# A change to a kernel

A Trainium2 kernel in raw Bass. Each change is traced through the code before it is run; then its result is given, and at the end why.

## The inputs

From the reference program:

~~~python
D_MODEL = 2048
BATCH = 1
SEQ = 256
DEPTH = 2
N_EVEN = (DEPTH + 1) // 2
N_ODD = DEPTH // 2
A_HEAD_DIM = 64
A_HEADS = D_MODEL // 128
A_KV_HEADS = A_HEADS // 8
A_WIDTH = A_HEADS * A_HEAD_DIM
A_KV_WIDTH = A_KV_HEADS * A_HEAD_DIM
WINDOW = 128
A_BLOCK = 128
ROPE_THETA = 10000.0
B_HEAD_DIM = 128
B_HEADS = (D_MODEL // 2) // B_HEAD_DIM
B_WIDTH = B_HEADS * B_HEAD_DIM
B_CHUNK = 16
LB_FLOOR = 1e-30
C_HEAD_DIM = 128
C_HEADS = D_MODEL // C_HEAD_DIM
C_WIDTH = C_HEADS * C_HEAD_DIM
C_BLOCK = 128
EVEN_SPLITS = [A_WIDTH, A_KV_WIDTH, A_KV_WIDTH, A_WIDTH, B_WIDTH, B_WIDTH, B_WIDTH, B_WIDTH]
EVEN_IN = sum(EVEN_SPLITS)
EVEN_MIX = A_WIDTH + B_WIDTH
ODD_IN = 4 * C_WIDTH
EPS = 1e-6
DEPTH_2 = 1
CHUNK = 64
MIX_WIDTH = D_MODEL
SSD_HEAD_DIM = 64
SSD_INNER = MIX_WIDTH // 2
SSD_HEADS = SSD_INNER // SSD_HEAD_DIM
SSD_GROUPS = 2
SSD_STATE = 128
SSD_CONV = 4
SSD_CONV_DIM = SSD_INNER + 2 * SSD_GROUPS * SSD_STATE
FOX_HEAD_DIM = 64
Q_BLOCK = 128
PEER_HEADS = 8
def setup_inputs(seed=0):
    out = dict(first_inputs(seed))
    for name, value in second_inputs(seed + 1).items():
        if name != "x":
            out[name + "_2"] = value
    return out
def setup_inputs(seed=0):
    import zlib
    import numpy as np
    out = dict(_drawn_inputs(seed))
    spreads = {}
    factors = {'q_norm_a': 8.0,
     'k_norm_a': 8.0,
     'sinks_a': 27.459,
     'g_norm_b': 3.469,
     'ln_odd': 2.881,
     'conv_b_2': 2.722,
     'ssd_norm_w_2': 18.788,
     'ln2_w_2': 16.911,
     'lnf_w_2': 7.884,
     'ln1_w_2': 4.268}
    for name, (base, spread) in spreads.items():
        noise = np.random.default_rng([zlib.crc32(name.encode()), seed]).standard_normal(out[name].shape)
        drawn = base * np.exp(spread * noise) if base else spread * noise
        out[name] = __import__('jax').numpy.asarray(drawn.astype(out[name].dtype))
    for name, factor in factors.items():
        out[name] = (out[name] * factor).astype(out[name].dtype)
    return out
~~~

## The kernel

This version passes the check below. Parts that the changes do not touch are left out, as marked.

~~~python
from contextlib import ExitStack
import numpy as np
import concourse.bass as bass
from concourse import mybir
F32 = mybir.dt.float32
F32R = mybir.dt.float32r
U32 = mybir.dt.uint32
BF16 = mybir.dt.bfloat16
ALU = mybir.AluOpType
ACT = mybir.ActivationFunctionType
AX = mybir.AxisListType
P = 128
T = 256
MT = T // P
# ... lines 15 to 18 left out
NEG = -1e30
# ... lines 20 to 23 left out
S_HEADS, S_HD, S_STATE = 16, 64, 128
F_HEADS, F_HD = 16, 64
# ... lines 26 to 40 left out
V_LN = 0
# ... lines 42 to 89 left out
TWO_TILE = last_tile("odd_out") + 1
# ... lines 91 to 94 left out
C_ACT_LAG, C_DVE_LAG = 2, 3
G_TURN = 8 * TWO_TILE + 29
F_GATE = 8 * TWO_TILE + 31
# ... lines 98 to 103 stand in the diff
SCORES_OUT_AT = 8 * (Q_TILE + 1) + 6
TOP_FIRST = 8 * (Q_TILE + 1) + 7
ATTEND_STEPS = 16 + 3
# ... lines 107 to 111 left out
def step_at(place, first, every, steps):
    k, r = divmod(place - first, every)
    return k if r == 0 and 0 <= k < steps else None
# ... lines 115 to 127 left out
class Chain:
    def __init__(self, eng, sem):
        self.eng, self.sem, self.n = eng, sem, 0
    def link(self, ins):
        self.n += 1
        ins.then_inc(self.sem, 1)
        self.eng.wait_ge(self.sem, self.n)
def two_blocks(nc, a, out):
    ctx = ExitStack()
    with ctx:
        def sb(name, shape, dt=F32):
            return ctx.enter_context(nc.sbuf_tensor(name, shape, dt))
        def sem(name):
            return ctx.enter_context(nc.semaphore(name))
        with ExitStack() as layers:
# ... lines 143 to 147 left out
            RAW = layer_sb("RAW", [P, 4, 2048])
# ... lines 149 to 151 left out
        XR = sb("XR", [P, MT, D])
        with ExitStack() as rounded:
            def rounded_sb(name, n, dt=F32R):
                return rounded.enter_context(nc.sbuf_tensor(name, [P, n], dt))
            rounded_sb("BEFORE_MSR", 13 * 1024, F32)
# ... lines 157 to 165 stand in the diff
        RDIAG = sb("RDIAG", [P, MT, P])
        YB = sb("YB", [P, 2, T])
        ID = sb("ID", [P, P])
        LE = sb("LE", [P, P])
        GT = sb("GT", [P, P])
        ONES = sb("ONES", [P, P])
# ... lines 172 to 175 left out
        COLS = sb("COLS", [P, V_COLS])
        ROPE = sb("ROPE", [P, 2, MT, 32])
        BC = sb("BC", [P, 208])
        SM = sb("SM", [P, 160])
        DTF = sb("DTF", [P, 2, MT, 16])
        BX = sb("BX", [P, 256])
        AMB = sb("AMB", [P, 512])
        RS = sb("RS", [P, T])
        banks = ctx.enter_context(nc.psum_tensor("bank", [P, 8 * 512], F32))
# ... lines 185 to 195 stand in the diff
            s_dt s_e s_a s_conv s_xbc s_xt s_xd s_cb s_cbm s_ag s_seg s_ex s_l s_y s_yg s_sq s_ss s_lnrs s_rs
            k_in k_t k_c q_s q_sc tk_iota tk_idx tk_e tk_g ln_in
            u_row0 u_row1 u_row2 u_row3 u_row4 u_row5 v_row0 v_row1 v_row2 v_row3 v_row4 v_row5
            u_dot p_gelu p_coef p_diag v_used o_add
            """.split()
        s = {n: sem(n) for n in names}
# ... lines 202 to 217 left out
        B_KE = [WORK[:, 2048:2944], BIG[:, 4, 0:896]]
        LFL = [LFL0[:, :], LFL1[:, :]]
        B_QE = [WORK[:, 1024:2048], BIG[:, 2, :]]
# ... lines 221 to 226 stand in the diff
            return view.rearrange("p (b c) -> p b c", b=2)
        A_S, A_PROBS, A_PT = (two_slots(WORK[:, 2560:3328]), two_slots(WORK[:, 3328:4096]),
                              two_slots(even_spare[:, 2304:3072]))
# ... lines 230 to 253 left out
        def _(sp):
            def load_tile(r, i, parity, first):
                t = r["base"] + i
                w = a[r["w"]]
                src = w.rearrange("(k p) n -> p k n", p=P)
                for j in range(4):
                    if r["base"] > 0 or not first:
                        sp.wait_ge(s["wl_done"], 8 * (t - 1) + 2 * (j + 1))
                    dst = RAW[:, j, :].rearrange("p (k n) -> p k n", k=4)[:, :, 0:r["width"]]
                    c = bass.ds(r["c0"] + i * r["width"], r["width"])
                    if r["kind"] == "gate":
                        sp.dma_start(dst[:, :, 0:32], src[:, 4 * j:4 * j + 4, 2560:2592]).then_inc(s[f"w_gate{j}"], 16)
                        sp.dma_start(dst[:, :, 32:48], src[:, 4 * j:4 * j + 4, 5648:5664]).then_inc(s[f"w_full{j}"], 16)
                    else:
                        sp.dma_start(dst, src[:, 4 * j:4 * j + 4, c]).then_inc(s[f"w_full{j}"], 16)
            for m in range(MT):
                sp.dma_start(XR[:, m, :], a["x"][0].rearrange("(m p) d -> p m d", p=P)[:, m, :]).then_inc(s["x_in"], 16)
            for ph in PHASES:
                if ph == "peer_q":
                    sp.wait_ge(s["y_l"], 48)
# ... lines 274 to 292 left out
        def _(pool):
# ... lines 294 to 300 left out
            pool.sem_inc(s["masks"], 1)
# ... lines 302 to 348 left out
            pool.sem_inc(s["masks"], 1)
# ... lines 350 to 358 left out
            for u in range(2 * B_HEADS):
# ... lines 360 to 363 left out
                if u == 1:
                    pool.wait_ge(s["y_l"], 8)
                ex, ke = B_EX[u % 2].rearrange(levels, l=8), B_KE[u % 2].rearrange(levels, l=LEVELS)
                k = chan(7, h)[:, m * P:(m + 1) * P]
                kk = k.unsqueeze(1).broadcast_to([P, LEVELS, P])
# ... lines 369 to 373 left out
            pool.wait_ge(s["y_l"], 16)
            link(pool.memset(CM, 1.0))
            link(pool.memset(CN, 0.0))
            for d0 in (0, 256):
# ... lines 378 to 397 stand in the diff
                    rc = SM[:, 24 + 2 * (h % 2):26 + 2 * (h % 2)]
                    pr = probs[:, h % 2, :]
# ... lines 400 to 405 stand in the diff
            pool.tensor_copy(IOTA, iota_i).then_inc(s["tk_iota"], 1)
            for n in range(N_PICKS + V_LAG):
                if n < N_PICKS:
# ... lines 409 to 411 left out
                    if n < 4:
                        pool.wait_ge(s["wl_done"], 8 * (N_TILES - 1) + 2 * (n + 1))
                    if n == 4:
                        pool.wait_ge(s["ws_used"], 8 * N_TILES)
# ... lines 416 to 431 left out
        def _(act):
# ... lines 433 to 435 left out
            def leave(r, i, parity, t):
# ... lines 437 to 439 left out
                if kind == "silu":
                    act.wait_ge(s["t_scaled"], r["silu"] + i + 1)
                    x = BIG[:, r["dest"] + i, :]
                    act.activation(x, x, ACT.Silu).then_inc(s["tile_free"], 1)
                    return
                act.wait_ge(s["ws_used"], 8 * (t + 1))
                if kind == "gate":
                    act.activation(GATES_T, bank[2 * parity][0:48, 0:T], ACT.Copy).then_inc(s["tile_free"], 1)
# ... lines 448 to 450 left out
                for b in range(2):
                    ps = bank[2 * parity + b]
                    rstd = SM[:, 20 + b:21 + b]
                    w = r["width"]
                    ins = act.activation(BIG[:, r["dest"] + i, b * 512:b * 512 + w], ps[:, 0:w], ACT.Copy,
                                         scale=rstd if kind == "tok" else 1.0)
                ins.then_inc(s["tile_free"], 1)
            def gates_out():
                act.wait_ge(s["g_t"], 1)
                act.wait_ge(s["n_rstd"], NORMED.index("two_in") + 1)
                for b in range(2):
                    for d in range(2):
                        ins = act.activation(DTF[:, d, b, :], bank[5][:, 64 * b + 32 * d:64 * b + 32 * d + 16], ACT.Copy,
                                             scale=SM[:, 20 + b:21 + b])
                ins.then_inc(s["g_t"], 1)
            def split(r, i, parity, first):
                t = r["base"] + i
                w = r["width"]
                for sub in range(8):
# ... lines 470 to 481 left out
                    if r["base"] > 0 or not first or sub >= 4:
                        act.wait_ge(s["ws_used"], 8 * t + (sub - 3))
# ... lines 484 to 486 left out
                    act.activation(WH[:, sl:sl + 2, 0:w], raw[:, k0:k0 + 2, 0:w], ACT.Copy)\
                        .then_inc(s["wh_done"], 1)
# ... lines 489 to 517 left out
            def xt_out(n, i):
                for g in (2 * i, 2 * i + 1):
                    act.wait_ge(s["n_t"], 8 * n + g + 1)
                    for kk in range(2):
                        kt = 2 * g + kk
                        act.activation(XT[:, kt, :], bank[4 + g % 4][:, kk * T:(kk + 1) * T], ACT.Copy,
                                       scale=COLS[:, V_LN + 16 * n + kt:V_LN + 16 * n + kt + 1])\
# ... lines 525 to 531 left out
                act.wait_ge(s["tile_free"], NORM_AT[n] // 8)
                square_chunk(n, 3)
            def norm_high(n, first=0):
                for g in range(first, 8):
                    act.wait_ge(s["n_t"], 8 * n + g + 1)
                    for kk in range(2):
                        kt = 2 * g + kk
                        act.activation(HH[:, kt, :], bank[4 + g % 4][:, kk * T:(kk + 1) * T], ACT.Copy,
                                       scale=COLS[:, V_LN + 16 * n + kt:V_LN + 16 * n + kt + 1])\
# ... lines 541 to 556 left out
            def a_copy(g):
                act.wait_ge(s["qk_t"], g + 1)
                dst = qT[:, 2 * g:2 * g + 2, :] if g < 4 else kT[:, :, :]
                act.activation(dst, bank[4 + g % 4][:, :].rearrange("p (k t) -> p k t", k=2), ACT.Copy)\
                    .then_inc(s["qk_c"], 1)
            def attend_step(p, i, S, probs, pt, sinks):
                if i < 16:
# ... lines 564 to 571 left out
                    if sinks is not None:
                        act.activation(SM[:, 40 + 2 * (h % 2):42 + 2 * (h % 2)], nm, ACT.Exp,
                                       bias=sinks[:, h:h + 1])
# ... lines 575 to 606 left out
            def gates_step(i):
# ... lines 608 to 611 left out
                    act.wait_ge(s["tile_free"], 8 + c)
# ... lines 613 to 615 left out
                elif part == 1:
                    act.wait_ge(s["b_vec"], 6)
                    act.wait_ge(s["b_lsg"], c + 1)
                    for h in range(4 * c, 4 * c + 4):
                        act.activation(b_f[:, h * T:(h + 1) * T], B_TMP[h % 4], ACT.Exp,
                                       bias=SM[:, 76 + h:77 + h]).then_inc(s["b_kin"], 1)
                else:
# ... lines 623 to 627 left out
                    act.activation(x, x, ACT.Ln, bias=SM[:, 23:24]).then_inc(s["b_x"], 1)
# ... lines 629 to 633 left out
            def softplus(v, tmp, sem_in, sem_out):
# ... lines 635 to 637 left out
                act.activation(tmp, tmp, ACT.Ln, bias=SM[:, 23:24]).then_inc(sem_out, 1)
# ... lines 639 to 645 left out
            def scores_out(i):
                for m in range(MT):
                    act.wait_ge(s["q_s"], 2 * i + m + 1)
                    act.activation(SC[:, m, i * NW:(i + 1) * NW], bank[2 * ((Q_TILE + i) % 2) + m], ACT.Copy,
                                   scale=SM[:, 20 + m:21 + m])\
                        .then_inc(s["q_sc"], 1)
            def beside(place):
                if place == A_PREPARE:
                    act.wait_ge(s["masks"], 2)
                    act.activation(MSR[:, 1024:1152], MS[:, 6, :], ACT.Copy).then_inc(s["b_ms"], 1)
                    act.activation(MSR[:, 896:1024], GT[:, :], ACT.Copy).then_inc(s["b_ms"], 1)
                    act.activation(MSR[:, 1152:1280], LE[:, :], ACT.Copy).then_inc(s["b_ms"], 1)
                    act.wait_ge(s["b_ms"], 1)
                    act.activation(MSR[:, 0:896], MS.rearrange("p l i -> p (l i)"), ACT.Copy).then_inc(s["b_ms"], 1)
# ... lines 660 to 671 left out
                for n, phase_ in ((1, "even_out"), (2, "odd_out"), (3, "two_out")):
# ... lines 673 to 682 left out
                    if j is not None:
                        act.wait_ge(s["tile_free"], t0 + j + 1)
                        square_chunk(n, j)
                for n in range(3):
                    if place == RS_AT[n] + 2:
                        act.wait_ge(s["r_row"], n + 1)
                        act.activation(RS[:, :], bank[4][:, 0:T], ACT.Copy).then_inc(s["r_set"], 1)
# ... lines 690 to 703 left out
                i = step_at(place, A_FIRST + ACT_LAG, 2, ATTEND_STEPS)
                if i is not None:
                    attend_step("a_", i, A_S, A_PROBS, A_PT, BC[:, A_SINK:A_SINK + 16])
                i = step_at(place, F_FIRST + ACT_LAG, 2, ATTEND_STEPS)
                if i is not None:
                    attend_step("f_", i, F_S, F_PROBS, F_PT, None)
                if place == G_TURN + 1:
# ... lines 711 to 716 stand in the diff
                    softplus(SM[:, 64:96], S_TMP, s["s_dt"], s["s_e"])
                g = step_at(place, S_CONV + 5, 4, 3)
                if g is not None:
# ... lines 720 to 722 left out
                if place == KEYS_AT + 2:
                    for g in range(4):
                        act.wait_ge(s["k_t"], g + 1)
                        act.activation(KEYS_T[:, g * 512:(g + 1) * 512], bank[4 + g], ACT.Copy).then_inc(s["k_c"], 1)
                i = step_at(place, SCORES_OUT_AT, 8, 3)
                if i is not None:
# ... lines 729 to 733 left out
            act.activation(COLS[:, V_CW:V_COLS], bank[0][:, V_ROWS:V_ROWS + 48], ACT.Copy).then_inc(s["cols_set"], 1)
# ... lines 735 to 737 left out
            def decays(u):
                act.wait_ge(s["b_es"], u + 1)
                if u == 1:
                    act.wait_ge(s["y_l"], 4)
# ... lines 742 to 753 left out
            def head_rms(h):
# ... lines 755 to 758 left out
                act.activation(BRS, BRS, ACT.Exp, scale=-0.5).then_inc(s["b_rs"], 1)
            def cross(h):
# ... lines 761 to 763 left out
                act.activation(CX, bank[6][:, 0:P], ACT.Copy).then_inc(s["b_cx"], 1)
# ... lines 765 to 787 left out
            for g in range(4):
                act.wait_ge(s["y_ready"], 16 + 4 * (g + 1))
                act.activation(HH[:, 4 * g:4 * g + 4, :], BIG[:, g, :].rearrange("p (b t) -> p b t", t=T), ACT.Copy)\
                    .then_inc(s["y_h"], 4)
# ... lines 792 to 815 stand in the diff
                    group_squares(0)
# ... lines 817 to 823 stand in the diff
                act.wait_ge(s["s_ss"], g + 1)
                act.activation(S_RS[g], bank[6 + g][:, 0:T], ACT.Ln, bias=SM[:, 22:23], scale=1.0 / 512)\
                    .then_inc(s["s_lnrs"], 1)
            for g in range(2):
                act.wait_ge(s["s_lnrs"], g + 1)
                act.activation(S_RS[g], S_RS[g], ACT.Exp, scale=-0.5).then_inc(s["s_rs"], 1)
            for g in range(2):
                act.wait_ge(s["y_ready"], 44 + 4 * g)
                act.activation(HH[:, 4 * g:4 * g + 4, :], BIG[:, g, :].rearrange("p (b t) -> p b t", t=T), ACT.Copy)\
# ... lines 833 to 836 left out
            def gate_exp(m, i, pairs):
                act.wait_ge(s["tk_e"], 4 * m + i + pairs)
                cols = GATE[:, m * PICKS + 32 * i:m * PICKS + 32 * (i + pairs)]
                act.activation(cols, cols, ACT.Exp).then_inc(s["tk_g"], pairs)
# ... lines 841 to 844 left out
            def root(m):
                act.wait_ge(s["n_sum"], 4 + m)
                link(act.activation(SM[:, 18 + m:19 + m], SM[:, 16 + m:17 + m], ACT.Ln, bias=SM[:, 22:23], scale=1.0 / D))
                act.activation(SM[:, 20 + m:21 + m], SM[:, 18 + m:19 + m], ACT.Exp, scale=-0.5).then_inc(s["n_rstd"], 1)
# ... lines 849 to 882 left out
        def _(dve):
# ... lines 884 to 886 left out
            def leave(r, i, parity, t):
                if r["kind"] in ("chan", "silu", "scaled", "eighth"):
                    dve.wait_ge(s["r_set"], NORMED.index(r["phase"]) + 1)
                    dve.wait_ge(s["ws_used"], 8 * (t + 1))
                    rs = RS[:, :].unsqueeze(1).broadcast_to([P, 2, T])
                    for b in range(2):
                        dst = BIG[:, r["dest"] + i, b * 512:(b + 1) * 512].rearrange("p (c t) -> p c t", c=2)
                        ps = bank[2 * parity + b].rearrange("p (c t) -> p c t", c=2)
# ... lines 895 to 899 left out
                    ins.then_inc(s["t_scaled" if r["kind"] == "silu" else "tile_free"], 1)
# ... lines 901 to 903 left out
                dve.wait_ge(s["ws_used"], 8 * (t + 1))
# ... lines 905 to 907 left out
                ins.then_inc(s["tile_free"], 1)
# ... lines 909 to 994 left out
                    dve.wait_ge(s["tile_free"], 3)
# ... lines 996 to 1145 left out
            def c_gate(g):
                dve.wait_ge(s["tile_free"], ODD_TILE + 13 + g)
                dve.wait_ge(s["c_out"], 4 * (g + 1))
                dve.tensor_tensor(BIG[:, g, :], BIG[:, g, :], BIG[:, 12 + g, :], ALU.mult).then_inc(s["y_ready"], 4)
            two = "p (m h) -> p m h"
            s_dt, f_lf = SM[:, 64:96], SM[:, 96:128]
            def per_head(at):
# ... lines 1153 to 1158 stand in the diff
                    return COLS[:, V_CW + 12 * j + k:V_CW + 12 * j + k + 1]
                link(dve.tensor_scalar(y, x, tap(3), COLS[:, V_CB + k:V_CB + k + 1], ALU.mult, ALU.add))
                for back in (1, 2, 3):
# ... lines 1162 to 1193 left out
            def top_part(m, i, part):
                hs, ps = slice(2 * i, 2 * i + 2), slice(32 * i, 32 * i + 32)
# ... lines 1196 to 1217 left out
                if part == 7:
# ... lines 1219 to 1221 left out
                    dve.tensor_copy(PICK[:, m, ps], SEL[:, 0, ps]).then_inc(s["tk_idx"], 1)
            def decays_low(u):
                dve.wait_ge(s["b_lf"], u + 1)
                dve.tensor_tensor(LFL[u % 2], bank[4][:, (u % 2) * P:(u % 2 + 1) * P], LFT[:, u % 2, :].bitcast(F32),
                                  ALU.subtract).then_inc(s["b_ll"], 1)
            def beside(place):
# ... lines 1228 to 1254 left out
                step = step_at(place, A_PREPARE, 2, A_PREPARE_STEPS)
                if step is not None:
                    a_prepare(step)
                i = step_at(place, A_FIRST + DVE_LAG, 2, ATTEND_STEPS)
                if i is not None:
                    attend_step("a_", i, A_S, AMASK[:, :], float(A_HD) ** -0.5, BC[:, A_SINK:A_SINK + 16], a_leave)
                i = step_at(place, F_FIRST + DVE_LAG, 2, ATTEND_STEPS)
                if i is not None:
                    attend_step("f_", i, F_S, FMASK[:, :], 1.0, None, f_leave)
                if place == F_GATE:
                    dve.wait_ge(s["g_t"], 2)
                    link(dve.tensor_tensor(f_lf.rearrange(two, m=2), DTF[:, 1, :, :], per_head(F_FB), ALU.add))
                    dve.tensor_scalar(f_lf, f_lf, -1.0, None, ALU.mult).then_inc(s["f_v"], 1)
# ... lines 1268 to 1274 stand in the diff
                        .then_inc(s["s_dt"], 1)
                if place == S_GATE + 4:
                    dve.wait_ge(s["s_e"], 1)
                    link(dve.scalar_tensor_tensor(S_DT, s_dt, 0.0, S_TMP, ALU.max, ALU.add))
# ... lines 1279 to 1284 stand in the diff
                    convolve(k)
            link(dve.memset(SM[:, 22:23], EPS))
# ... lines 1287 to 1299 left out
            def masked(u):
# ... lines 1301 to 1310 left out
                dve.tensor_tensor(am, am, AMB[:, :], ALU.add).then_inc(s["b_am"], 1)
# ... lines 1312 to 1340 left out
            def c_low(g):
                dve.wait_ge(s["y_h"], 16 + 4 * (g + 1))
                dve.tensor_tensor(HL[:, 4 * g:4 * g + 4, :], BIG[:, g, :].rearrange("p (b t) -> p b t", t=T),
                                  HH[:, 4 * g:4 * g + 4, :].bitcast(F32), ALU.subtract).then_inc(s["y_l"], 4)
# ... lines 1345 to 1348 left out
            dve.wait_ge(s["tile_free"], last_tile("two_in") + 1)
            DT = S_DT
            XD = BIG[:, 14:16, :].rearrange("p a b -> p (a b)").rearrange("p (m h d) -> p m h d", m=2, h=16)
            for g in range(4):
                m, hh = g // 2, g % 2
                dve.wait_ge(s["s_xt"], g + 1)
                dve.tensor_tensor(XD[:, m, 8 * hh:8 * hh + 8, :],
# ... lines 1356 to 1362 stand in the diff
                dve.tensor_copy(CB[:, g, P:256], bank[2 + g][:, P:256])
                dve.tensor_tensor(CB[:, g, 256:384], bank[2 + g][:, 256:384], LE[:, :], ALU.mult)\
# ... lines 1365 to 1371 stand in the diff
                if i == 3:
                    y_low_eight(32, 8, BIG[:, 5:7, :])
                if i < S_HEADS:
                    h = i
                    dve.wait_ge(s["s_ex"], h + 1)
                    if h >= 2:
                        dve.wait_ge(s["s_y"], h - 1)
                    dve.tensor_tensor(sL[:, h % 2, :], sE[:, h % 2, :], CB[:, h // 8, :], ALU.mult)\
# ... lines 1380 to 1387 left out
            def ssd_low(g):
                dve.wait_ge(s["y_h"], 44 + 4 * g)
                dve.tensor_tensor(HL[:, 4 * g:4 * g + 4, :], BIG[:, g, :].rearrange("p (b t) -> p b t", t=T),
                                  HH[:, 4 * g:4 * g + 4, :].bitcast(F32), ALU.subtract).then_inc(s["y_l"], 4)
# ... lines 1392 to 1420 left out
            def scale(m, c0, c1):
# ... lines 1422 to 1476 left out
        def _(pe):
            def mm(dst, lhsT, rhs, start, stop):
                return pe.matmul(dst, lhsT, rhs, start=start, stop=stop, skip_group_check=True)
            inputs = {"even_in": ("n_l", 0), "even_out": ("y_l", 0), "odd_in": ("n_l", 16), "odd_out": ("y_l", 16),
                      "two_in": ("n_l", 32), "two_out": ("y_l", 40), "peer_q": ("n_l", 48)}
            def tile(r, i, parity, first):
# ... lines 1483 to 1485 left out
                for sub in range(8):
                    beside(8 * t + sub)
                    if sub == 0 and (r["base"] >= 2 or i >= 2):
                        pe.wait_ge(s["tile_free"], t - 1)
                    if sub == 0 and r["phase"] == "peer_q" and isinstance(i, int) and i >= 2:
                        pe.wait_ge(s["q_sc"], 2 * (i - 1))
                    if first and (r["base"] == 0 or RUNS[[x["base"] for x in RUNS].index(r["base"]) - 1]["phase"] != r["phase"]):
                        name, before = inputs[r["phase"]]
                        pe.wait_ge(s[name], before + min(2 * sub + 2, 48 - before if name == "y_l" else 16))
                    pe.wait_ge(s["wl_done"], 8 * t + sub + 1)
                    for kk in range(2):
# ... lines 1497 to 1499 left out
                        if toks:
                            for m in range(MT):
                                ms = slice(m * P, (m + 1) * P)
                                dst = bank[2 * parity + m][:, 0:w]
# ... lines 1504 to 1506 left out
                        elif r["kind"] == "gate":
                            dst = bank[2 * parity][0:w, 0:T]
# ... lines 1509 to 1511 left out
                        else:
                            for c in range(4):
                                cs = slice(c * P, (c + 1) * P)
                                dst = bank[2 * parity + c // 2][:, (c % 2) * T:(c % 2 + 1) * T]
# ... lines 1516 to 1518 left out
                    ins.then_inc(s["ws_used"], 1)
            def norm_t(n, groups):
                for g in groups:
# ... lines 1522 to 1525 left out
                    for kk in range(2):
                        for m in range(MT):
                            c0 = (2 * g + kk) * P
                            ins = pe.transpose(bank[4 + g % 4][:, kk * T + m * P:kk * T + (m + 1) * P],
                                               XR[:, m, c0:c0 + P], ID[:, :])
                    ins.then_inc(s["n_t"], 1)
            def phase(name):
                over_tiles(pe, name, tile)
                if not name.endswith("out") and name != "even_in":
                    pe.wait_ge(s["tile_free"], last_tile(name) + 1)
            q_t = BIG[:, 0:2, :].rearrange("p a b -> p (a b)")
# ... lines 1537 to 1543 stand in the diff
                for kk in range(2):
                    for m in range(MT):
                        if g < 4:
                            pair = 2 * g + kk
                            o = (pair // 4) * 1024 + m * 512 + (pair % 4) * P
                            src = q_t[:, o:o + P]
                        else:
                            src = kd[:, m, kk, :]
                        ins = pe.transpose(bank[4 + g % 4][:, kk * T + m * P:kk * T + (m + 1) * P], src, ID[:, :])
# ... lines 1553 to 1577 left out
            def a_score(h, ps):
# ... lines 1579 to 1582 left out
                mm(ps[:, 0:P], q[:, 0:P], k[:, 0:P], True, True)
                return mm(ps[:, P:384], q[:, P:T], k[:, 0:T], True, True)
            def a_value(h, m):
                o = m * 512 + P + 64 * (h // 8)
                return BIG[:, 2, o:o + 64]
# ... lines 1588 to 1602 stand in the diff
                o = m * 512 + (h % 8) * 64
                return BIG[:, 9 + h // 8, o:o + 64]
            def c_value(h, m):
                return BIG[:, 8 + h // 4, m * 512 + (h % 4) * P:m * 512 + (h % 4 + 1) * P]
            def stick_step(i):
                if i < C_HEADS:
                    h = i
                    ps = bank[4 + h % 2]
                    q, k = chan(0, h), chan(4, h)
                    if h == 0:
                        pe.wait_ge(s["tile_free"], ODD_TILE + 8)
# ... lines 1614 to 1616 left out
                    mm(ps[:, T:384], k[:, P:T], q[:, P:T], False, True).then_inc(s["c_z"], 1)
                if 1 <= i <= C_HEADS:
                    h = i - 1
                    ps = bank[4 + h % 2]
# ... lines 1621 to 1623 left out
                    mm(ps[:, P:T], NONES[:, :], sp_[:, T:384], False, True).then_inc(s["c_e"], 1)
                if i >= 3:
                    h = i - 3
                    pe.wait_ge(s["c_w"], h + 1)
                    if h % 4 == 0:
                        pe.wait_ge(s["tile_free"], ODD_TILE + 9 + h // 4)
# ... lines 1630 to 1641 left out
            def level_sums(u):
# ... lines 1643 to 1655 left out
                dst = bank[1].rearrange("p (a b) -> p a b", b=256) if m else bank[1] if u else bank[3]
                mm(dst, LFT[:, m, :], ends, True, False)
                mm(dst, LFL[m], ends, False, True).then_inc(s["b_es"], 1)
# ... lines 1659 to 1666 left out
            def scores(i):
                pe.wait_ge(s["k_c"], 4)
                pe.wait_ge(s["tile_free"], Q_TILE + i + 1)
                for m in range(MT):
                    ps = bank[2 * ((Q_TILE + i) % 2) + m]
# ... lines 1672 to 1675 left out
            def beside(place):
                for n in range(1, 4):
                    i = step_at(place, NORM_AT[n] - 21, 8, 3)
                    if i is not None:
                        pe.wait_ge(s["tile_free"], NORM_AT[n] // 8 - 3 + i)
                        norm_t(n, (2 * i, 2 * i + 1))
                    if place == NORM_AT[n] + 1:
                        pe.wait_ge(s["tile_free"], NORM_AT[n] // 8)
                        norm_t(n, (6, 7))
                for n in range(3):
                    if place == RS_AT[n]:
                        pe.wait_ge(s["masks"], 2)
# ... lines 1688 to 1697 left out
                if place == B_LEVELS:
                    pe.wait_ge(s["tile_free"], OUT_TILE - 1)
# ... lines 1700 to 1703 left out
                if i is not None:
                    scores(i)
                i = step_at(place, C_FIRST, 3, C_STEPS)
                if i is not None:
                    stick_step(i)
                if place == A_TURN:
                    pe.wait_ge(s["masks"], 2)
                    pe.wait_ge(s["aq_ready"], 3)
                    for g in range(4):
                        a_turn(g)
                if place == A_TURN + 1:
                    a_turn(4)
# ... lines 1716 to 1721 stand in the diff
                        ins = pe.transpose(bank[5][:, 64 * b:64 * b + 48], GATES_T[:, b * P:(b + 1) * P], ID[0:48, 0:48])
                    ins.then_inc(s["g_t"], 1)
                i = step_at(place, F_FIRST, 2, ATTEND_STEPS)
                if i is not None:
                    attend_step("f_", i, f_score, F_PROBS, F_PT, f_value, 32)
            pe.wait_ge(s["masks"], 1)
            pe.wait_ge(s["vec_in"], 16 * N_VEC)
            pe.transpose(bank[0][:, 0:V_ROWS], WORK[0:V_ROWS, 0:P], ID[0:V_ROWS, 0:V_ROWS])
            pe.transpose(bank[0][:, V_ROWS:V_ROWS + 48], WORK[0:48, P:2 * P], ID[0:48, 0:48]).then_inc(s["vec_t"], 1)
# ... lines 1731 to 1749 left out
            def products(u):
# ... lines 1751 to 1757 left out
                for l in range(8):
                    dst = bank[2 + l // 4][:, (l % 4) * P:(l % 4 + 1) * P]
# ... lines 1760 to 1769 left out
            def square_sums(h):
# ... lines 1771 to 1773 left out
                mm(bank[5 + 2 * (h % 2)][:, T:2 * T], ONES[:, :], BSQ, True, True).then_inc(s["b_ss"], 1)
# ... lines 1775 to 1793 left out
            for g in range(4):
# ... lines 1795 to 1797 left out
                for j in range(4):
                    k = 4 * hh + j
                    ins = pe.transpose(bank[g % 2][:, j * P:(j + 1) * P],
                                       XBC[:, k * T + m * P:k * T + (m + 1) * P], ID[:, :])
                ins.then_inc(s["s_xt"], 1)
            for g in range(2):
                B, C = XBC[:, (8 + g) * T:(9 + g) * T], XBC[:, (10 + g) * T:(11 + g) * T]
# ... lines 1805 to 1813 stand in the diff
                    ins = mm(bank[6 + g][:, 0:T], ONES[:, :], S_SQ[g][:, j * T:(j + 1) * T], j == 0, j == 3)
                ins.then_inc(s["s_ss"], 1)
            for i in range(S_HEADS + 1):
                if i == 14:
# ... lines 1818 to 1832 stand in the diff
                    pe.wait_ge(s["s_l"], h + 1)
                    if j >= 2:
                        pe.wait_ge(s["s_yg"], j - 1)
                    o = bank[j % 2][64 * (h % 2):64 * (h % 2) + 64, :]
                    mm(o[:, 0:T], XD[:, 0, h, :], sL[:, h % 2, 0:T], True, False)
                    mm(o[:, P:T], XD[:, 1, h, :], sL[:, h % 2, T:384], False, True).then_inc(s["s_y"], 1)
# ... lines 1839 to 1878 left out
~~~

## The check

Each version is built for the chip and then run in the instruction-level simulator with its race detector on. The run must end, and the outputs must be finite and agree with the reference within bounds. A version can fail by a data race, a semaphore race, a deadlock, NaN or inf, wrong values, a read of memory that it has not written, or a refusal by the build. The simulator fills memory that was never written with NaN and refuses most reads of bytes that still belong to an earlier tile.

## Change 1, to the kernel above

~~~diff
--- before.py
+++ after.py
@@ -98,6 +98,7 @@
 F_FIRST = 8 * TWO_TILE + 47
 S_GATE = 8 * TWO_TILE + 70
 S_CONV = 8 * TWO_TILE + 78
+S_ROWS = 8 * TWO_TILE + 90
 Q_TILE = last_tile("two_out") + 1
 KEYS_AT = 8 * (Q_TILE + 1)
 SCORES_AT = 8 * (Q_TILE + 1) + 1
@@ -157,9 +158,14 @@
             MSR = rounded_sb("MSR", 1280)
             rounded_sb("BEFORE_LFT", 1024, F32)
             LFT2 = rounded_sb("LFT2", 2 * P)
-            rounded_sb("BEFORE_LFL0", 512 + 2944, F32)
+            rounded_sb("BEFORE_ROWS", 512, F32)
+            ROWS = rounded_sb("ROWS", 3 * T)
+            rounded_sb("BEFORE_LFL0", 2944 - 3 * T, F32)
             LFL0 = rounded_sb("LFL0", P)
-            rounded_sb("BEFORE_LFL1", 1024, F32)
+            NEG_R = rounded_sb("NEG_R", P)
+            rounded_sb("BEFORE_ONES_R", 640, F32)
+            ONES_R = rounded_sb("ONES_R", P)
+            ID_R = rounded_sb("ID_R", P)
             LFL1 = rounded_sb("LFL1", P)
         BIG = sb("BIG", [P, 16, 1024])
         WORK = sb("WORK", [P, 4096])
@@ -185,11 +191,11 @@
         bank = [banks[:, 512 * i:512 * (i + 1)] for i in range(8)]
         names = """
             const_in vec_in masks vec_t cols_set x_in lnf_in out_done eps_set act_chain dve_chain pool_chain
-            w_full0 w_full1 w_full2 w_full3 w_gate0 w_gate1 w_gate2 w_gate3 g_t wh_done wl_done ws_used tile_free
+            w_full0 w_full1 w_full2 w_full3 w_gate0 w_gate1 w_gate2 w_gate3 g_t r_of r_v r_c r_hi r_lo r_one wh_done wl_done ws_used tile_free
             n_rstd n_sq n_sum n_x n_t n_xt n_h n_l r_diag r_row r_set t_scaled y_ready y_h y_l
             aq_ready qk_t qk_c
             a_score a_soft a_exp a_rcp a_pn a_pt a_ptc a_pv
-            f_score f_soft f_exp f_rcp f_pn f_pt f_ptc f_pv f_lg f_lf f_v f_e
+            f_score f_soft f_exp f_rcp f_pn f_pt f_ptc f_pv f_lg f_v f_e
             b_vec b_e b_lsg b_kin b_x b_logf b_ml b_lt b_lf b_ll b_ms b_es b_ex b_qe b_ke b_att b_msk b_am b_cross b_cx b_kx b_lev b_ov
             b_sq b_ss b_rs
             c_mask c_z c_exp c_sp c_e c_min c_w c_pv c_out
@@ -221,6 +227,11 @@
         B_AM = [WORK[:, 3072:3584], WORK[:, 3584:4096]]
         S_SQ = [BIG[:, 7, :], BIG[:, 8, :]]
         S_RS = [WORK[:, 3456:3712], WORK[:, 3824:4080]]
+        ROW_HEAD = [ROWS[0:48, 0:T], ROWS[0:48, T:2 * T]]
+        ROW_ALL = ROWS[0:48, 2 * T:3 * T]
+        F_COLS, S_COLS = AMB[:, 0:96], AMB[:, 96:192]
+        S_BIAS = AMB[:, 192:240]
+        ROW_OF = AMB[0:48, 240:256]
         CM = WORK[:, 3072:3456]
         CN = WORK[:, 3456:3840]
         def two_slots(view):
@@ -378,20 +389,22 @@
                 select(CM[:, d0:d0 + P], ALU.is_gt, 0.0, 0, [[1, P]], -1)
                 select(CN[:, d0:d0 + P], ALU.is_gt, NEG, 0, [[1, P]], -1)
             pool.sem_inc(s["c_mask"], 1)
-            lg = WORK[:, 0:768].rearrange("p (b c) -> p b c", b=2)
-            lf = SM[:, 96:128].rearrange("p (m h) -> p m h", m=2)
-            pool.wait_ge(s["f_lf"], 1)
+            pool.wait_ge(s["y_l"], 32)
+            link(pool.memset(AMB[:, 0:256], 0.0))
+            link(pool.tensor_copy(ROW_OF[0:16, :], ID[0:16, 0:16]))
+            pool.tensor_copy(ROW_OF[32:48, :], ID[32:48, 32:48]).then_inc(s["r_of"], 1)
+            pool.wait_ge(s["r_of"], 1)
+            def row_of(h, sem):
+                return pool.tensor_scalar(ROW_HEAD[h % 2], ROW_ALL.bitcast(F32), ROW_OF[:, h:h + 1], None, ALU.mult)\
+                    .then_inc(s[sem], 1)
+            pool.wait_ge(s["r_lo"], 1)
             probs = F_PROBS
             for i in range(F_HEADS + 2):
                 if i < F_HEADS:
                     h = i
                     if h >= 2:
                         pool.wait_ge(s["f_score"], h - 1)
-                    g = lg[:, h % 2, :]
-                    pool.tensor_scalar(g[:, 0:P], GT[:, :], lf[:, 0, h:h + 1], None, ALU.mult)
-                    pool.tensor_scalar(g[:, P:256], ONES[:, :], lf[:, 1, h:h + 1], None, ALU.mult)
-                    pool.tensor_scalar(g[:, 256:384], GT[:, :], lf[:, 1, h:h + 1], None, ALU.mult)\
-                        .then_inc(s["f_lg"], 1)
+                    row_of(h, "f_lg")
                 if i >= 2:
                     h = i - 2
                     pool.wait_ge(s["f_rcp"], h + 1)
@@ -400,6 +413,12 @@
                     pool.tensor_scalar(pr[:, 0:P], pr[:, 0:P], rc[:, 0:1], None, ALU.mult)
                     pool.tensor_scalar(pr[:, P:384], pr[:, P:384], rc[:, 1:2], None, ALU.mult)\
                         .then_inc(s["f_pn"], 1)
+            pool.wait_ge(s["r_lo"], 2)
+            for h in range(S_HEADS):
+                pool.wait_ge(s["f_score"], F_HEADS)
+                if h >= 2:
+                    pool.wait_ge(s["s_seg"], h - 1)
+                row_of(h, "s_ag")
             pool.wait_ge(s["y_l"], 48)
             iota_i = WORK[:, 3968:4096].bitcast(mybir.dt.int32)
             link(pool.iota(iota_i, [[1, P]], base=0, channel_multiplier=0))
@@ -711,6 +730,18 @@
                     gates_out()
                 if place == F_GATE + 2:
                     softplus(SM[:, 96:128], F_TMP, s["f_v"], s["f_e"])
+                    act.activation(ONES_R[:, :], ONES[:, :], ACT.Copy)
+                    act.activation(ID_R[:, :], ID[:, :], ACT.Copy)
+                    act.activation(NEG_R[:, :], GT[:, :], ACT.Copy, scale=NEG).then_inc(s["r_one"], 1)
+                i = step_at(place, F_GATE + 8, S_ROWS + 2 - F_GATE - 8, 2)
+                if i is not None:
+                    act.wait_ge(s["r_c"], i + 1)
+                    if i == 1:
+                        act.wait_ge(s["f_lg"], F_HEADS)
+                        for c in range(3):
+                            act.activation(S_BIAS[:, 16 * c:16 * c + 16], bank[6][:, 16 * c:16 * c + 16], ACT.Copy,
+                                           scale=1.0 if c == 1 else -1.0)
+                    act.activation(ROW_ALL, bank[5][0:48, 0:T], ACT.Copy).then_inc(s["r_hi"], 1)
                 if place == S_GATE + 2:
                     act.wait_ge(s["s_dt"], 1)
                     act.activation(S_AEX, BC[:, S_AL:S_AL + 16], ACT.Exp)
@@ -792,24 +823,11 @@
             phase("odd_out")
             phase("two_in")
             sE = WORK[:, 768:1536].rearrange("p (b c) -> p b c", b=2)
-            ag = WORK[:, 0:768].rearrange("p (b c) -> p b c", b=2)
-            acol = SM[:, 64:96].rearrange("p (m h) -> p m h", m=2)
-            act.wait_ge(s["masks"], 2)
-            act.wait_ge(s["s_a"], 1)
-            def after(h):
-                if h >= 2:
-                    act.wait_ge(s["s_seg"], h - 1)
-                g = ag[:, h % 2, :]
-                act.activation(g[:, 0:P], GT[:, :], ACT.Copy, scale=acol[:, 0, h:h + 1])
-                act.activation(g[:, P:256], ONES[:, :], ACT.Copy, scale=acol[:, 1, h:h + 1])
-                act.activation(g[:, 256:384], GT[:, :], ACT.Copy, scale=acol[:, 1, h:h + 1]).then_inc(s["s_ag"], 1)
+            act.wait_ge(s["r_hi"], 2)
             def group_squares(g):
                 act.wait_ge(s["s_yg"], 4 * (g + 1))
                 act.activation(S_SQ[g], BIG[:, g, :], ACT.Square).then_inc(s["s_sq"], 1)
-            after(0)
             for h in range(S_HEADS):
-                if h + 1 < S_HEADS:
-                    after(h + 1)
                 if h == 1:
                     y_high_eight(32, 8, BIG[:, 5:7, :])
                 if h == 12:
@@ -817,7 +835,10 @@
                 act.wait_ge(s["s_seg"], h + 1)
                 if h >= 2:
                     act.wait_ge(s["s_l"], h - 1)
-                act.activation(sE[:, h % 2, :], bank[4 + h % 2][:, 0:384], ACT.Exp).then_inc(s["s_ex"], 1)
+                for c in range(3):
+                    ins = act.activation(sE[:, h % 2, c * P:(c + 1) * P], bank[4 + h % 2][:, c * P:(c + 1) * P], ACT.Exp,
+                                         bias=S_BIAS[:, 16 * c + h:16 * c + h + 1])
+                ins.then_inc(s["s_ex"], 1)
             fetch_ln()
             group_squares(1)
             for g in range(2):
@@ -1153,6 +1174,10 @@
                 return BC[:, at:at + 16].unsqueeze(1).broadcast_to([P, 2, 16])
             XB = BIG[:, 2:5, :].rearrange("p a b -> p (a b)")
             XBC = BIG[:, 11:14, :].rearrange("p a b -> p (a b)")
+            def rows_low(i):
+                dve.wait_ge(s["r_hi"], i + 1)
+                lo = ROWS[32:48, 2 * T:3 * T]
+                dve.tensor_tensor(lo, bank[5][32:48, 0:T], lo.bitcast(F32), ALU.subtract).then_inc(s["r_lo"], 1)
             def convolve(k):
                 x, y = XB[:, k * T:(k + 1) * T], XBC[:, k * T:(k + 1) * T]
                 def tap(j):
@@ -1268,7 +1293,15 @@
                 if place == F_GATE + 4:
                     dve.wait_ge(s["f_e"], 1)
                     link(dve.scalar_tensor_tensor(f_lf, f_lf, 0.0, F_TMP, ALU.max, ALU.add))
-                    dve.tensor_scalar(f_lf, f_lf, -1.0, None, ALU.mult).then_inc(s["f_lf"], 1)
+                    dve.wait_ge(s["r_of"], 1)
+                    for m in range(MT):
+                        dst = F_COLS[:, 48 * m:48 * m + 48].rearrange("p (a h) -> p a h", a=3)[:, 0:3:2, :]
+                        src = f_lf[:, 16 * m:16 * m + 16].unsqueeze(1).broadcast_to([P, 2, 16])
+                        ins = dve.tensor_scalar(dst, src, 1.0 if m else -1.0, None, ALU.mult)
+                    ins.then_inc(s["r_v"], 1)
+                i = step_at(place, F_GATE + 9, S_ROWS + 3 - F_GATE - 9, 2)
+                if i is not None:
+                    rows_low(i)
                 if place == S_GATE:
                     dve.wait_ge(s["g_t"], 2)
                     dve.tensor_tensor(s_dt.rearrange(two, m=2), DTF[:, 0, :, :], per_head(S_DTB), ALU.add)\
@@ -1279,6 +1312,10 @@
                     link(dve.tensor_scalar(S_AEX, S_AEX, -1.0, None, ALU.mult))
                     dve.tensor_tensor(s_dt.rearrange(two, m=2), S_DT.rearrange(two, m=2),
                                       S_AEX.unsqueeze(1).broadcast_to([P, 2, 16]), ALU.mult).then_inc(s["s_a"], 1)
+                    dve.wait_ge(s["s_a"], 1)
+                    dst = S_COLS.rearrange("p (m a h) -> p m a h", m=2, a=3)[:, :, 0:3:2, :]
+                    dve.tensor_copy(dst, s_dt.rearrange(two, m=2).unsqueeze(2).broadcast_to([P, 2, 2, 16]))\
+                        .then_inc(s["r_v"], 1)
                 k = step_at(place, S_CONV, 1, 12)
                 if k is not None:
                     dve.wait_ge(s["tile_free"], TWO_TILE + 8 + k // 4)
@@ -1356,7 +1393,7 @@
                                   bank[g % 2][:, :].rearrange("p (h d) -> p h d", h=8),
                                   DT[:, 16 * m + 8 * hh:16 * m + 8 * hh + 8].unsqueeze(2).broadcast_to([P, 8, 64]),
                                   ALU.mult).then_inc(s["s_xd"], 1)
-            CB = WORK[:, 2688:3456].rearrange("p (g c) -> p g c", g=2)
+            CB = WORK[:, 2304:3072].rearrange("p (g c) -> p g c", g=2)
             for g in range(2):
                 dve.wait_ge(s["s_cb"], g + 1)
                 dve.tensor_tensor(CB[:, g, 0:P], bank[2 + g][:, 0:P], LE[:, :], ALU.mult)
@@ -1365,7 +1402,7 @@
                     .then_inc(s["s_cbm"], 1)
             dve.wait_ge(s["s_cbm"], 2)
             sE = WORK[:, 768:1536].rearrange("p (b c) -> p b c", b=2)
-            sL = WORK[:, 1792:2560].rearrange("p (b c) -> p b c", b=2)
+            sL = WORK[:, 1536:2304].rearrange("p (b c) -> p b c", b=2)
             ZS = BIG[:, 0:2, :].rearrange("p a b -> p (a b)")
             dve.wait_ge(s["masks"], 2)
             for i in range(S_HEADS + 2):
@@ -1537,7 +1574,6 @@
             kd = WORK[:, 3584:4096].rearrange("p (m g c) -> p m g c", m=2, g=2)
             qT = WORK[:, 0:2048].rearrange("p (k t) -> p k t", k=8)
             kT = WORK[:, 2048:2560].rearrange("p (k t) -> p k t", k=2)
-            lg = WORK[:, 0:768].rearrange("p (b c) -> p b c", b=2)
             def a_turn(g):
                 if g == 4:
                     pe.wait_ge(s["qk_c"], 1)
@@ -1588,15 +1624,16 @@
             def f_score(h, ps):
                 r = slice(64 * (h % 2), 64 * (h % 2) + 64)
                 q, k = chan(5, h // 2)[r, :], chan(7, h // 2)[r, :]
-                g = lg[:, h % 2, :]
+                g = ROW_HEAD[h % 2]
                 if h == 0:
+                    pe.wait_ge(s["r_one"], 1)
+                    pe.wait_ge(s["r_lo"], 1)
                     pe.wait_ge(s["tile_free"], TWO_TILE + 5)
                 pe.wait_ge(s["f_lg"], h + 1)
                 mm(ps[:, 0:P], q[:, 0:P], k[:, 0:P], True, False)
                 mm(ps[:, P:384], q[:, P:T], k, False, False)
-                mm(ps[:, 0:P], LE[:, :], g[:, 0:P], False, False)
-                mm(ps[:, P:T], ONES[:, :], g[:, 0:P], False, False)
-                return mm(ps[:, P:384], LE[:, :], g[:, P:384], False, True)
+                mm(ps[:, 0:P], ONES_R[0:48, :], g[:, 0:P], False, False)
+                return mm(ps[:, P:384], ONES_R[0:48, :], g, False, True)
             def f_value(h, m):
                 if h % 8 == 0 and m == 0:
                     pe.wait_ge(s["tile_free"], TWO_TILE + 6 + h // 8)
@@ -1716,6 +1753,19 @@
                 i = step_at(place, A_FIRST, 2, ATTEND_STEPS)
                 if i is not None:
                     attend_step("a_", i, a_score, A_PROBS, A_PT, a_value, 0)
+                if place == F_GATE + 6:
+                    pe.wait_ge(s["r_v"], 1)
+                    mm(bank[5][0:48, 0:P], F_COLS[:, 0:48], GT[:, :], True, False)
+                    mm(bank[5][0:48, P:T], F_COLS[:, 48:96], LE[:, :], False, True).then_inc(s["r_c"], 1)
+                if place == S_ROWS:
+                    pe.wait_ge(s["r_v"], 2)
+                    pe.wait_ge(s["f_soft"], F_HEADS)
+                    pe.wait_ge(s["f_ptc"], F_HEADS)
+                    mm(bank[5][0:48, 0:P], S_COLS[:, 0:48], LE[:, :], True, False)
+                    mm(bank[5][0:48, P:T], S_COLS[:, 48:96], LE[:, :], False, True)
+                    mm(bank[6][:, 0:16], LE[:, :], S_COLS[:, 0:16], True, False)
+                    mm(bank[6][:, 16:32], GT[:, :], S_COLS[:, 0:16], False, False)
+                    mm(bank[6][:, 32:48], LE[:, :], S_COLS[:, 48:64], False, True).then_inc(s["r_c"], 1)
                 if place == G_TURN:
                     pe.wait_ge(s["tile_free"], TWO_TILE + 3)
                     for b in range(MT):
@@ -1805,9 +1855,9 @@
                 mm(bank[2 + g][:, 0:T], B[:, 0:P], C, True, True)
                 mm(bank[2 + g][:, T:384], B[:, P:T], C[:, P:T], False, True).then_inc(s["s_cb"], 1)
             XD = BIG[:, 14:16, :].rearrange("p a b -> p (a b)").rearrange("p (m h d) -> p m h d", m=2, h=16)
-            ag = WORK[:, 0:768].rearrange("p (b c) -> p b c", b=2)
-            sL = WORK[:, 1792:2560].rearrange("p (b c) -> p b c", b=2)
+            sL = WORK[:, 1536:2304].rearrange("p (b c) -> p b c", b=2)
             pe.wait_ge(s["s_xd"], 4)
+            pe.wait_ge(s["r_lo"], 2)
             def group_sums(g):
                 pe.wait_ge(s["s_sq"], g + 1)
                 for j in range(4):
@@ -1818,15 +1868,15 @@
                     group_sums(0)
                 if i < S_HEADS:
                     h = i
-                    g = ag[:, h % 2, :]
+                    g = ROW_HEAD[h % 2]
                     ps = bank[4 + h % 2]
                     pe.wait_ge(s["s_ag"], h + 1)
                     if h >= 2:
                         pe.wait_ge(s["s_ex"], h - 1)
-                    mm(ps[:, 0:P], g[:, 0:P], LE[:, :], True, False)
-                    mm(ps[:, P:T], g[:, 0:P], ONES[:, :], False, False)
-                    mm(ps[:, P:T], g[:, P:T], LE[:, :], False, False)
-                    mm(ps[:, T:384], g[:, T:384], LE[:, :], False, True).then_inc(s["s_seg"], 1)
+                    mm(ps[:, 0:T], ONES_R[0:48, :], g, True, False)
+                    mm(ps[:, T:384], ONES_R[0:48, :], g[:, P:T], False, False)
+                    mm(ps[:, 0:P], ID_R[:, :], NEG_R[:, :], False, False)
+                    mm(ps[:, T:384], ID_R[:, :], NEG_R[:, :], False, True).then_inc(s["s_seg"], 1)
                 if i >= 1:
                     h = i - 1
                     j = h // 2
~~~

### Trace

1. Hunks, in order.
- `S_ROWS` = 8·TWO_TILE+90.
- The rounded stack gains `ROWS`, `NEG_R`, `ONES_R` and `ID_R`.
- Semaphores `r_of r_v r_c r_hi r_lo r_one` are added and `f_lf` is removed.
- `ROW_HEAD` and `ROW_ALL` view `ROWS`. `F_COLS`, `S_COLS`, `S_BIAS` and `ROW_OF` view `AMB`.
- Pool: clears `AMB[:, 0:256]`, builds `ROW_OF`, and makes one 48x256 row tile per head for `f_lg` and then `s_ag`.
- Act: makes the constants, two `ROW_ALL` copies out of bank 5 and `S_BIAS` out of bank 6. It loses `after(h)`, and its exp gains a bias in three pieces.
- DVE: fills `F_COLS` and `S_COLS`, adds `rows_low`, moves `CB` to 2304:3072 and `sL` to 1536:2304.
- PE: drops `lg`, changes the f-score bias matmuls, adds row sums into banks 5 and 6, and changes the segment matmuls.

2. Layout, in words from the start of `BIG`. MSR is 13312..14592, LFT2 is 15616..15872, and 512 of padding ends at 16384, where `WORK` begins. `ROWS` is WORK 0:768. Padding of 2944−768=2176 puts `LFL0` at WORK 2944:3072, where it was. `NEG_R` is 3072:3200, then 640, `ONES_R` 3840:3968, `ID_R` 3968:4096. 128+640+128+128=1024, so `LFL1` stays where it was too.

3. Do the new constants meet live data? `CM` and `CN` (3072:3840) belong to the odd block. Act writes `NEG_R` after `softplus(..., s["f_v"], s["f_e"])`, whose `f_v` comes from DVE in two_in, after its odd work. `S_RS[1]` is 3824:4080 and overlaps `ONES_R` and `ID_R`, but it is written only after `s_ss` = 2. That needs `s_sq` = 2, which needs `s_yg` 8, after every segment matmul. `iota_i` (3968:4096) waits for `y_l` 48, later still. The lines placing `F_S`, `F_PROBS`, `F_PT`, `F_TMP`, `S_TMP`, `S_DT` and `GATES_T` are left out, so their distance from the new tiles cannot be read.

4. AMB. Its printed user is `masked(u)` on DVE, in the even block. Pool waits `y_l` 32, reached by DVE's `c_low(3)` later on the same queue. The memset and first copy are linked, and the second raises `r_of`, which pool awaits. DVE waits `r_of` 1 before `F_COLS`, so the zero middle columns are in place. `ROW_OF` ends at 256, inside the memset, and its rows 16:32 are zero.

5. Forget-gate algebra. `f_lf` now holds softplus, that is −log f. The old bias on block 0 was the sum over k<s≤q. It equals sum(s>k) minus a term of q alone, which softmax drops. For block-1 queries, block-0 keys give sum(s>k) of log f0 and block-1 keys give −sum(s≤k) of log f1, plus one common row term. With scale −1 for m=0 against `GT` and +1 for m=1 against `LE`, both signs match. The result is row-invariant.

6. Hi and lo. Act rounds all 48 rows of bank 5 into `ROW_ALL`; DVE replaces rows 32:48 by bank minus rounded. Rows 0:16 and 32:48 both hold the same head sums (a=0 and a=2). `ROW_OF[:, h]` is 1 at rows h and 32+h. ONES over 48 rows adds hi+lo. Starts 0 and 32 are quadrant starts, and the DVE op has one PSUM input.

7. Step places. Act: first 39, every 92−39=53, so 39 and 92. DVE: 40 and 93. PE: 37 and 90. Lags are 2 and 3, equal to `C_ACT_LAG, C_DVE_LAG`. Does place 93 exist? Passing code already has `S_CONV + 5` every 4, three times, reaching 91. The tile holding 91 spans 88..95, so 92 and 93 occur.

8. Can the chain stall? PE 37 needs `r_v` 1 from DVE 35, which needs `f_e` from act 33, `f_v` from DVE 31 and `g_t` 2 from act 30. PE 90 needs `r_v` 2 (DVE 74), and `f_soft` 16 and `f_ptc` 16 from attend steps ending by 85 or 86. Act 92 needs `f_lg` 16, which pool gives after `f_score` 14. No wait points forward.

9. Pool slots. Head 0 writes `ROW_HEAD[0]` after `r_lo` 1. Head 2 waits `f_score` 1, head 15 waits `f_score` 14. In the second loop pool waits `r_lo` 2 and `f_score` 16; head 2 waits `s_seg` 1, head 15 `s_seg` 14. Act's second `ROW_ALL` write waits `f_lg` 16, so no reader remains. Reuse is ordered.

10. Bank 5. At 37 the gates' reads are finished through `g_t` 2. Head 0's score waits `r_lo` 1, so later bank-5 scores follow both row reads. At 90, `f_soft` 16 covers the score reads. Bank 6 is guarded by `f_ptc` 16; which bank f_pv uses is left out, so that guard cannot be fully checked. After 90, PE's `r_lo` 2 covers act's bank 6 reads, which precede `r_hi` 2, as well as DVE's.

11. PSUM bits. Bank 5 first has start=True on 0:P, then start=False on P:T. The Trainium skill's page PSUM — Partial Sum Buffer says a first_mm clears the whole bank on the quadrants touched, so P:T overwrites. M=48 clears partitions 0:64 both times. Segment T:384 and bank 6 columns 16:48 work the same way.

12. SSD algebra. Old piece 0 is cum0[t]−cum0[j]; now the row gives cum0[t] and the bias −cum0[j]. Piece 1 is cum1[t]+sum(s>j)a0, from `GT`, scale +1. Piece 2 is cum1[t]−cum1[j], columns 48:64. `ID_R`ᵀ·`NEG_R` adds −1e30 only where j>t, on pieces 0 and 2, so exp gives 0 there and `CB`·LE meets no inf. The unmasked side adds zero.

13. `S_COLS`: DVE waits `s_a` 1 before the copy; [P,2,2,16] matches on both sides. `S_BIAS` writes precede act's `r_hi` 2, which act waits for before its exps. Removed waits: `masks` 2 is already taken by act at `A_PREPARE`; `s_a` reaches act through `r_v`, `r_c`.

14. `CB` and `sL`: 768:1536, 1536:2304 and 2304:3072 are disjoint and end at `NEG_R`. `sL` changes on both DVE and PE; `CB` has one printed definition. Attention there ended before, since PE passed `f_ptc` 16 and DVE its own leaves.

15. Operands. Each new float32r matmul has both sides F32R; the fp32 ones are fp32 on both. Odd heads now put K=64 at partition 64 and K=48 at partition 0 into one bank, where K=128 matmuls followed before. The same page says different row tiles writing one bank may collide on the chip. Whether the simulator models two TensorE row tiles at once is not shown; matmuls are issued in order on one queue and the sums themselves are unaffected. This remains open rather than proven.

16. Weighing. No printed line gives a missing wait, an unwritten read or a wrong sign. The riskiest accesses are the bank 6 sums at `S_ROWS`, held by `pe.wait_ge(s["f_ptc"], F_HEADS)`, and the odd-head row tiles of step 15. The row arithmetic reproduces both biases, with hi and lo keeping the precision. The forecast is that the version passes.

Verdict before the run: it passes the check (chance of passing: 77 in 100).

### Result

The version failed with a data race.

~~~text
PsumBankConflict: PSUM bank conflict (core 0): PE WRITE(bank) and the earlier PE WRITE(bank) both use PSUM bank 5, partitions 0-31, and nothing orders them: the earlier instruction is PE instruction #7034 and engine PE is only synchronized with PE instructions through #6980. PSUM collision: two Tensor Engine matmuls from different row tiles (stationary operands at SBUF partitions 64 and 0, tiling mode 64x128) write the same PSUM bank quadrant (partitions 0-127 and 0-127) without ordering. The PE array runs different row tiles of one tiling mode concurrently; on trn2 this is NRT error 1004 (PSUM_COLLISION) at 4 or more fp32 columns per matmul and silently wrong sums at 1-2 columns.
Prior Instruction I-17955 :  PE Matmult out=[dt.float32@bank_set+2688:[[4096, 128], [1, 256]]] in=[dt.float32@BIG_set+1055744:[[16384, 64], [1, 256]], dt.float32@BIG_set+1053824:[[16384, 64], [1, 128]]] start_tensor_calc=False stop_tensor_calc=False tile_size=(64, 128) tile_position=(64, 0) 
Current Instruction I-17956 :  PE Matmult out=[dt.float32@bank_set+2560:[[4096, 128], [1, 128]]] in=[dt.float32r@ROWS_set+256:[[768, 48], [1, 128]], dt.float32r@ONES_R_set:[[128, 48], [1, 128]]] start_tensor_calc=False stop_tensor_calc=False tile_size=(64, 128) tile_position=(0, 0) 
~~~

## Trying a fix

Step 15 of the trace found this and left it open. In `f_score`, an odd head's bank 5 products start at partition 64 (I-17955), its `ONES_R[0:48, :]` products at partition 0 (I-17956), both in mode 64x128. A repair can make PE wait between them for completion. Even heads stay on one row tile; segment matmuls mix K=48 with K=128, another mode.

~~~diff
--- before.py
+++ after.py
@@ -196,5 +196,5 @@
             aq_ready qk_t qk_c
             a_score a_soft a_exp a_rcp a_pn a_pt a_ptc a_pv
-            f_score f_soft f_exp f_rcp f_pn f_pt f_ptc f_pv f_lg f_v f_e
+            f_score f_soft f_exp f_rcp f_pn f_pt f_ptc f_pv f_lg f_v f_e f_qk
             b_vec b_e b_lsg b_kin b_x b_logf b_ml b_lt b_lf b_ll b_ms b_es b_ex b_qe b_ke b_att b_msk b_am b_cross b_cx b_kx b_lev b_ov
             b_sq b_ss b_rs
@@ -1632,5 +1632,6 @@
                 pe.wait_ge(s["f_lg"], h + 1)
                 mm(ps[:, 0:P], q[:, 0:P], k[:, 0:P], True, False)
-                mm(ps[:, P:384], q[:, P:T], k, False, False)
+                mm(ps[:, P:384], q[:, P:T], k, False, False).then_inc(s["f_qk"], 1)
+                pe.wait_ge(s["f_qk"], h + 1)
                 mm(ps[:, 0:P], ONES_R[0:48, :], g[:, 0:P], False, False)
                 return mm(ps[:, P:384], ONES_R[0:48, :], g, False, True)
~~~

Head h's second query-key matmul raises `f_qk` to h + 1 on completion, and PE waits for that count before the first partition-0 matmul, so the two row tiles cannot overlap in bank 5. The increment precedes its wait on the same queue, so no deadlock arises. One semaphore is added. The remaining risk is a fault after this point, in the bank 6 sums, the segment matmuls mixing K=48 and K=128, or the moved tiles; the arithmetic is unchanged. Chance of passing: 80 in 100.

The patched version passed the check.

The run confirms that completion ordering between an odd head's two row tiles clears the message, and nothing else failed behind it; the patched version was not run on a chip. The patch cures the fault and keeps the whole change, but its wait also holds even heads, whose tiles share partition 0 and need no such wait. The printed segment matmuls need no such wait for the check to pass.

## Why change 1 failed

Different row tiles of one tiling mode must not write one bank × quadrant at once, and queue order does not prevent it. The rule is in the message and on the Trainium skill's page "PSUM — Partial Sum Buffer". Before the change, `LE[:, :]` and `ONES[:, :]` spanned all 128 rows, so an odd head's score matmuls held no second row tile of the 64x128 mode.

A chip would be harmed: that page measured error 1004 at four or more fp32 columns.

The trace in hindsight. The forecast was wrong. Step 15 reached the place: "Odd heads now put K=64 at partition 64 and K=48 at partition 0 into one bank". It even cited the row-tile warning. It then set the warning aside with "matmuls are issued in order on one queue and the sums themselves are unaffected".

The first half is true but gives no protection: different row tiles of one tiling mode run concurrently on the array whatever the order of issue. The second half has no support, since the page on PSUM reports error 1004 or silently wrong sums.

The printed lines were enough: `r = slice(64 * (h % 2), 64 * (h % 2) + 64)` is followed by `ONES_R[0:48, :]` into the same `ps`, with no wait between them.

Step 15 left a certain adjacency, present on every odd head, as merely open. Step 16 listed it among the riskiest accesses but still said "No printed line gives a missing wait", which is false for this pair, and forecast a pass. The bank 6 guard that step 10 could not fully check stands unchanged in the patched version, which passed.

To carry over. When a change shortens the contraction of a matmul or moves its start partition, compare its start partition and row-tile size with those of neighbouring matmuls into the same PSUM bank and quadrant. Two different row tiles of one tiling mode need real ordering, which TensorE queue order does not give.
